# A change to a kernel

A Trainium2 kernel in Tile. Each change is traced through the code before it is run; then its result is given, and at the end why.

## The inputs

From the reference program:

~~~python
D_MODEL = 2048
BATCH = 1
SEQ = 256
DEPTH = 2
N_MIXERS = 4
HEAD_DIM = 128
N_SB_HEADS = D_MODEL // HEAD_DIM
N_FOX_HEADS = D_MODEL // HEAD_DIM
SWA_HEAD_DIM = 64
N_SWA_HEADS = D_MODEL // SWA_HEAD_DIM
N_SWA_KV_HEADS = N_SWA_HEADS // 8
WINDOW = 128
MLA_HEADS = D_MODEL // 128
Q_LORA = D_MODEL // 4
KV_LORA = D_MODEL // 8
QK_NOPE = 128
QK_ROPE = 64
V_HEAD = 128
ROPE_THETA = 10000.0
MEM_LEN = 256
MEM_HEADS = 4
MEM_HEAD_DIM = 128
D_FF = ((8 * D_MODEL // 3 + 255) // 256) * 256
CONV_WIDTH = 3
NUM_BUCKETS = 32
MAX_DISTANCE = 128
Q_BLOCK = 128
EPS = 1e-6
SB_W = N_SB_HEADS * HEAD_DIM
FOX_W = N_FOX_HEADS * HEAD_DIM
SWA_W = N_SWA_HEADS * SWA_HEAD_DIM
SWA_KV_W = N_SWA_KV_HEADS * SWA_HEAD_DIM
MLA_W = MLA_HEADS * V_HEAD
MEM_W = MEM_HEADS * MEM_HEAD_DIM
kernel_name = 'hybrid_interleaved_sb_fox_swa_mla'
~~~

The reference program's inputs, by name, type and shape:

~~~text
x: float32 [1, 256, 2048]
mem: float32 [1, 256, 2048]
positions: int32 [1, 256]
rel_bias: float32 [32, 32]
attn_norm: float32 [2, 2048]
mem_norm: float32 [2, 2048]
w_mem_kv: float32 [2, 2048, 1024]
ffn_norm: float32 [2, 2048]
ffn_w_up: float32 [2, 2048, 11264]
ffn_conv_w: float32 [2, 3, 11264]
ffn_conv_b: float32 [2, 11264]
ffn_w_down: float32 [2, 5632, 2048]
final_norm: float32 [2048]
sb_w_in: float32 [1, 2048, 6656]
sb_w_out: float32 [1, 2560, 2048]
fox_w_in: float32 [1, 2048, 6672]
fox_b_f: float32 [1, 16]
fox_w_out: float32 [1, 2560, 2048]
swa_w_in: float32 [0, 2048, 3072]
swa_sinks: float32 [0, 32]
swa_w_out: float32 [0, 2560, 2048]
mla_w_in: float32 [0, 2048, 1344]
mla_q_norm: float32 [0, 512]
mla_w_uq: float32 [0, 512, 3072]
mla_kv_norm: float32 [0, 256]
mla_w_ukv: float32 [0, 256, 4096]
mla_w_out: float32 [0, 2560, 2048]
~~~

## The kernel

This version passes the check below.

~~~python
from contextlib import ExitStack
import concourse.bass as bass
import concourse.tile as tile
from concourse import mybir
from concourse._compat import with_exitstack
from concourse.masks import make_identity
F32 = mybir.dt.float32
F32R = mybir.dt.float32r
BF16 = mybir.dt.bfloat16
AF = mybir.ActivationFunctionType
ALU = mybir.AluOpType
AX = mybir.AxisListType
P = 128
T = 256
HD = 128
MH = 4
EPS = 1e-6
SCALE = HD ** -0.5
NEG = -1e30
CW = 1024
def thirds(nf):
    a = (nf + 2) // 3
    b = (nf - a + 1) // 2
    return [a, b, nf - a - b]
class Trunk:
    def __init__(self, ctx, tc, a, out):
        self.tc, self.nc, self.a, self.out = tc, tc.nc, a, out
        self.KT = a["xT"].shape[1]
        self.NH = a["wq0"].shape[0]
        self.NF = a["wg0"].shape[0]
        pool = lambda n, b, **k: ctx.enter_context(tc.tile_pool(name=n, bufs=b, **k))
        self.cp = pool("const", 1)
        self.rawp = pool("raw", 5)
        self.whp = pool("wh", 3)
        self.wlp = pool("wl", 3)
        self.actp = pool("act", MH + max(self.NH, self.KT))
        self.vp = pool("v", 2)
        self.qkp = pool("qk", 2)
        self.tmp = pool("tmp", 8)
        self.smp = pool("soft", 3)
        self.sm = pool("small", 2)
        self.rp = pool("rp", 2)
        self.ps = pool("acc", 4, space=bass.MemoryType.PSUM)
        self.pm = pool("misc", 4, space=bass.MemoryType.PSUM)
        self.n = 0
    def nm(self, s):
        self.n += 1
        return f"{s}_{self.n}"
    def T_(self, n=384, dt=F32):
        return self.tmp.tile([P, 384], dt, tag="tmp", name=self.nm("t"))[:, :n]
    def bank(self, pool):
        tag = "acc" if pool is self.ps else "misc"
        return pool.tile([P, 512], F32, tag=tag, name=self.nm("ps"))
    def act_slot(self):
        return self.actp.tile([P, 2 * T], F32R, tag="act", name=self.nm("act"))
    def consts(self):
        nc, cp, a = self.nc, self.cp, self.a
        KT, NH = self.KT, self.NH
        def load(name, shape):
            t = cp.tile(shape, F32, tag=name, name=name)
            nc.scalar.dma_start(t, a[name])
            return t
        self.gains = load("gains", [P, 7, KT])
        self.cw = load("convw", [P, 2, 3, 2 * self.NF])
        self.cb = load("convb", [P, 2, 2 * self.NF])
        self.bf = load("bf", [P, NH])
        self.ident = cp.tile([P, P], F32, tag="ident", name="ident")
        make_identity(nc, self.ident)
        self.ones = cp.tile([P, P], F32, tag="ones", name="ones")
        nc.gpsimd.memset(self.ones, 1.0)
        self.mhalf = cp.tile([P, 2], F32, tag="mhalf", name="mhalf")
        nc.gpsimd.memset(self.mhalf, -0.5)
        self.identb = cp.tile([P, P], BF16, tag="identb", name="identb")
        nc.vector.tensor_copy(self.identb, self.ident)
        def tri(name, dt, op, inside, outside, cm, pat, base=0):
            t = self.T_(P)
            nc.gpsimd.memset(t, inside)
            nc.gpsimd.affine_select(out=t, in_=t, compare_op=op, fill=outside, base=base,
                                    pattern=[[pat, P]], channel_multiplier=cm)
            r = cp.tile([P, P], dt, tag=name, name=name)
            nc.vector.tensor_copy(r, t)
            return r
        self.negL = tri("negL", F32R, ALU.is_ge, -1.0, 0.0, 1, -1)
        self.mstrict = tri("mstrict", BF16, ALU.is_gt, 0.0, NEG, -1, 1)
        self.mcausal = tri("mcausal", BF16, ALU.is_ge, 0.0, NEG, 1, -1)
        self.U = tri("U", F32, ALU.is_ge, 1.0, 0.0, -1, 1)
        self.negones = cp.tile([P, P], F32R, tag="negones", name="negones")
        nc.vector.tensor_scalar(out=self.negones, in0=self.ones, scalar1=-1.0, scalar2=None, op0=ALU.mult)
        self.keep = cp.tile([P, 3, P], F32, tag="keep", name="keep")
        nc.gpsimd.memset(self.keep, 1.0)
        for b in (0, 2):
            nc.gpsimd.affine_select(out=self.keep[:, b, :], in_=self.keep[:, b, :], compare_op=ALU.is_gt,
                                    fill=0.0, base=0, pattern=[[1, P]], channel_multiplier=-1)
        self.sel = cp.tile([P, NH], BF16, tag="sel", name="sel")
        nc.gpsimd.memset(self.sel, 0.0)
        for b in (0, 32, 64):
            nc.gpsimd.affine_select(out=self.sel, in_=self.sel, compare_op=ALU.not_equal, fill=1.0,
                                    base=-b, pattern=[[-1, NH]], channel_multiplier=1)
    def stream(self, src):
        nc = self.nc
        n = src.shape[-1]
        raw = self.rawp.tile([P, CW], F32, tag="raw", name=self.nm("raw"))[:, :n]
        nc.sync.dma_start(raw, src)
        wh = self.whp.tile([P, CW], F32R, tag="wh", name=self.nm("wh"))[:, :n]
        wl = self.wlp.tile([P, CW], F32R, tag="wl", name=self.nm("wl"))[:, :n]
        nc.scalar.copy(wh, raw)
        nc.vector.tensor_tensor(out=wl, in0=raw, in1=wh.bitcast(F32), op=ALU.subtract)
        return wh, wl
    def mm(self, out, l, r, start=False, stop=False, **k):
        self.nc.tensor.matmul(out, l, r, start=start, stop=stop, **k)
    def mm3(self, out, lh, ll, rh, rl, start, stop, **k):
        self.mm(out, lh, rh, start, False, **k)
        self.mm(out, lh, rl, False, False, **k)
        self.mm(out, ll, rh, False, stop, **k)
    def colmm(self, ps, w, c0, acts, start, stop):
        wh, wl = w
        for i, x in enumerate(acts):
            s = slice((c0 + i) * P, (c0 + i + 1) * P)
            self.mm3(ps[:, :T], wh[:, s], wl[:, s], x[:, :T], x[:, T:],
                     start and i == 0, stop and i == len(acts) - 1)
    def col_job(self, src, acts):
        ps = self.bank(self.ps)
        per = CW // P
        for c in range(0, len(acts), per):
            part = acts[c:c + per]
            w = self.stream(src[:, c * P:(c + len(part)) * P])
            self.colmm(ps, w, 0, part, c == 0, c + per >= len(acts))
        return ps
    def row_job(self, src, acts):
        pss = [self.bank(self.ps) for _ in range(2)]
        for c in range(src.shape[0]):
            wh, wl = self.stream(src[c])
            for i in range(2):
                x = acts[2 * c + i]
                s = slice(i * 512, (i + 1) * 512)
                first = c == 0 and i == 0
                last = c == src.shape[0] - 1 and i == 1
                for b in range(2):
                    self.mm3(pss[b], x[:, b * P:(b + 1) * P], x[:, T + b * P:T + (b + 1) * P],
                             wh[:, s], wl[:, s], first, last)
        return pss
    def split(self, dst_h, dst_l, src):
        self.nc.scalar.copy(dst_h, src)
        self.nc.vector.tensor_tensor(out=dst_l, in0=src, in1=dst_h.bitcast(F32), op=ALU.subtract)
    def gain_split(self, dst, x, g):
        nc = self.nc
        nc.scalar.activation(dst[:, :T], x, AF.Copy, scale=g)
        nc.vector.scalar_tensor_tensor(out=dst[:, T:], in0=x, scalar=g, in1=dst[:, :T].bitcast(F32),
                                       op0=ALU.mult, op1=ALU.subtract)
    def add_square(self, ssq, x, first, pool=False):
        nc = self.nc
        sq = ssq if first else self.T_(T)
        if pool:
            nc.gpsimd.tensor_tensor(out=sq, in0=x, in1=x, op=ALU.mult)
        else:
            nc.scalar.activation(sq, x, AF.Square)
        if not first:
            eng = nc.gpsimd if pool else nc.vector
            eng.tensor_tensor(out=ssq, in0=ssq, in1=sq, op=ALU.add)
    def new_ssq(self):
        return self.rp.tile([P, T], F32, tag="ssq", name=self.nm("ssq"), bufs=1)
    def rnorm(self, ssq):
        nc = self.nc
        ps = self.bank(self.pm)
        for b in range(2):
            self.mm(ps[:, b:b + 1], ssq[:, b * P:(b + 1) * P], self.ones[:, 0:1], b == 0, b == 1,
                    skip_group_check=True)
        ms = self.sm.tile([P, 2], F32, tag="ms", name=self.nm("ms"))
        nc.vector.tensor_scalar(out=ms, in0=ps[:, 0:2], scalar1=1.0 / (self.KT * P), scalar2=EPS,
                                op0=ALU.mult, op1=ALU.add)
        rcol = self.sm.tile([P, 2], F32, tag="rcol", name=self.nm("rcol"))
        nc.gpsimd.tensor_tensor(out=rcol, in0=ms, in1=self.mhalf, op=ALU.pow)
        dg = self.T_(T)
        for b in range(2):
            nc.vector.tensor_scalar(out=dg[:, b * P:(b + 1) * P], in0=self.ident, scalar1=rcol[:, b:b + 1],
                                    scalar2=None, op0=ALU.mult)
        ps2 = self.bank(self.pm)
        self.mm(ps2[:, :T], self.ones, dg, True, True)
        rB = self.rp.tile([P, T], F32, tag="rB", name=self.nm("rB"))
        nc.scalar.copy(rB, ps2[:, :T])
        return rcol, rB
    def scaled_split(self, dst, ps, rB):
        t = self.T_(T)
        self.nc.vector.tensor_tensor(out=t, in0=ps[:, :T], in1=rB, op=ALU.mult)
        self.split(dst[:, :T], dst[:, T:], t)
    def row_split(self, dst, pss, rcol):
        nc = self.nc
        for b in range(2):
            s = rcol[:, b:b + 1]
            nc.scalar.activation(dst[:, b, 0], pss[b], AF.Copy, scale=s)
            nc.vector.scalar_tensor_tensor(out=dst[:, b, 1], in0=pss[b], scalar=s, in1=dst[:, b, 0].bitcast(F32),
                                           op0=ALU.mult, op1=ALU.subtract)
    def tri_values(self, v, hs, a_h, a_l):
        ps = self.bank(self.pm)
        self.mm3(ps[:, :T], v[:, 0, 0, hs], v[:, 0, 1, hs], a_h[:, :T], a_l[:, :T], True, True)
        self.mm3(ps[:, P:T], v[:, 1, 0, hs], v[:, 1, 1, hs], a_h[:, T:], a_l[:, T:], False, True,
                 skip_group_check=True)
        o = self.act_slot()
        self.split(o[:, :T], o[:, T:], ps[:, :T])
        return o
    def sb_head(self, q, k, v, hs):
        nc = self.nc
        z = self.bank(self.pm)
        self.mm3(z[:, :T], k[:, :P], k[:, T:T + P], q[:, :T], q[:, T:], True, True)
        self.mm3(z[:, T:384], k[:, P:T], k[:, T + P:], q[:, P:T], q[:, T + P:], False, True,
                 skip_group_check=True)
        zz = z[:, :384]
        e = self.T_()
        nc.scalar.activation(e, zz, AF.Abs)
        nc.scalar.activation(e, e, AF.Exp, scale=-1.0)
        nc.scalar.activation(e, e, AF.Ln, bias=1.0)
        sp = self.T_()
        nc.vector.scalar_tensor_tensor(out=sp, in0=zz, scalar=0.0, in1=e, op0=ALU.max, op1=ALU.add)
        nc.vector.tensor_tensor(out=sp, in0=sp, in1=self.keep.rearrange("p a b -> p (a b)"), op=ALU.mult)
        sh, sl = self.T_(dt=F32R), self.T_(dt=F32R)
        self.split(sh, sl, sp)
        kw = dict(stop=True, skip_group_check=True)
        for s in (sh, sl):
            self.mm(z[:, :T], self.negL, s[:, :T], **kw)
            self.mm(z[:, P:T], self.negones, s[:, T:], **kw)
            self.mm(z[:, T:384], self.negL, s[:, T:], **kw)
        self.mm(z[:, :P], self.identb, self.mstrict, **kw)
        self.mm(z[:, T:384], self.identb, self.mstrict, **kw)
        w = self.T_()
        nc.scalar.activation(w, zz, AF.Exp)
        ah, al = self.T_(dt=F32R), self.T_(dt=F32R)
        self.split(ah, al, w)
        return self.tri_values(v, hs, ah, al)
    def softmax(self, ps, parts):
        nc = self.nc
        w = self.smp.tile([P, 512], F32, tag="sm", name=self.nm("sm"))
        nmx = self.sm.tile([P, 2], F32, tag="nmx", name=self.nm("nmx"))
        den = self.sm.tile([P, 2], F32, tag="den", name=self.nm("den"))
        for i, s in enumerate(parts):
            nc.vector.tensor_reduce(out=nmx[:, i:i + 1], in_=ps[:, s], axis=AX.X, op=ALU.max, negate=True)
            nc.scalar.activation(w[:, s], ps[:, s], AF.Exp, bias=nmx[:, i:i + 1], accum_out=den[:, i:i + 1])
        rec = self.sm.tile([P, 2], F32, tag="rec", name=self.nm("rec"))
        nc.vector.reciprocal(rec, den)
        for i, s in enumerate(parts):
            nc.vector.tensor_scalar(out=w[:, s], in0=w[:, s], scalar1=rec[:, i:i + 1], scalar2=None, op0=ALU.mult)
        return w
    def fox_gates(self, xg, rcol):
        nc = self.nc
        KT, NH = self.KT, self.NH
        n = KT * NH
        raw = self.rawp.tile([P, CW], F32, tag="raw", name="wfraw")[:, :n].rearrange("p (k h) -> p k h", h=NH)
        nc.sync.dma_start(raw, self.a["wf"])
        wf = self.whp.tile([P, CW], F32R, tag="wh", name="wf")[:, :2 * n].rearrange("p (k a h) -> p k a h", a=2, h=NH)
        nc.scalar.copy(wf[:, :, 0, :], raw)
        nc.vector.tensor_tensor(out=wf[:, :, 1, :], in0=raw, in1=wf[:, :, 0, :].bitcast(F32),
                                op=ALU.subtract)
        ps = self.bank(self.pm)
        W = 2 * NH
        for k in range(KT):
            for b in range(2):
                self.mm(ps[:, b * W:(b + 1) * W], xg[k][:, b * P:(b + 1) * P],
                        wf[:, k].rearrange("p a h -> p (a h)"), k == 0 and b == 0, False, skip_group_check=True)
                self.mm(ps[:, b * W:b * W + NH], xg[k][:, T + b * P:T + (b + 1) * P], wf[:, k, 0, :],
                        False, k == KT - 1 and b == 1, skip_group_check=True)
        pv = ps[:, :2 * W].rearrange("p (b a h) -> p b a h", b=2, a=2)
        low = self.sm.tile([P, 2, NH], F32, tag="flow", name="flow")
        nc.scalar.copy(low, pv[:, :, 1, :])
        f = self.sm.tile([P, 2, NH], F32, tag="f", name="f")
        nc.vector.tensor_tensor(out=f, in0=pv[:, :, 0, :], in1=low, op=ALU.add)
        for b in range(2):
            nc.vector.scalar_tensor_tensor(out=f[:, b], in0=f[:, b], scalar=rcol[:, b:b + 1], in1=self.bf,
                                           op0=ALU.mult, op1=ALU.add)
        e = self.sm.tile([P, 2, NH], F32, tag="fe", name="fe")
        nc.scalar.activation(e, f, AF.Abs)
        nc.scalar.activation(e, e, AF.Exp, scale=-1.0)
        nc.scalar.activation(e, e, AF.Ln, bias=1.0)
        nc.vector.scalar_tensor_tensor(out=low, in0=f, scalar=0.0, in1=f, op0=ALU.max, op1=ALU.subtract)
        nc.vector.tensor_tensor(out=e, in0=e, in1=low, op=ALU.add)
        spf = self.T_(T).rearrange("p (b r) -> p b r", b=2)
        nc.gpsimd.memset(spf, 0.0)
        for r in (0, 32, 64):
            nc.vector.tensor_copy(spf[:, :, r:r + NH], e)
        ps = self.bank(self.pm)
        self.mm(ps[:, :P], spf[:, 0], self.U, True, True)
        self.mm(ps[:, P:T], spf[:, 0], self.ones, False, False, skip_group_check=True)
        self.mm(ps[:, P:T], spf[:, 1], self.U, False, True, skip_group_check=True)
        c = self.T_(T)
        nc.scalar.copy(c, ps[:, :T])
        parts = [self.tmp.tile([P, 2 * 384], BF16, tag="tmp", name=f"cpart{i}")[:, :T] for i in range(2)]
        self.c3 = self.cp.tile([P, T], BF16, tag="c3", name="c3")
        rest = self.T_(T)
        nc.vector.tensor_copy(parts[0], c)
        nc.vector.tensor_tensor(out=rest, in0=c, in1=parts[0], op=ALU.subtract)
        nc.vector.tensor_copy(parts[1], rest)
        nc.vector.tensor_tensor(out=self.c3, in0=rest, in1=parts[1], op=ALU.subtract)
        nc.vector.tensor_copy(self.c3[0:32], parts[0][0:32])
        nc.vector.tensor_copy(self.c3[32:64], parts[1][32:64])
        self.n3 = self.cp.tile([P, T], BF16, tag="n3", name="n3")
        nc.vector.tensor_scalar(out=self.n3, in0=self.c3, scalar1=-1.0, scalar2=None, op0=ALU.mult)
    def fox_head(self, q, k, v, hs, h):
        nc = self.nc
        s = self.bank(self.pm)
        kw = dict(stop=True, skip_group_check=True)
        q0 = slice(0, P)
        self.mm3(s[:, :T], q[:, P:T], q[:, T + P:], k[:, :T], k[:, T:], True, True)
        self.mm3(s[:, T:384], q[:, :P], q[:, T:T + P], k[:, :P], k[:, T:T + P], False, **kw)
        c3, n3, sel = self.c3, self.n3, self.sel[:, h:h + 1].to_broadcast([P, P])
        for j in range(2):
            self.mm(s[:, j * P:(j + 1) * P], n3[:, P:T], sel, **kw)
        self.mm(s[:, T:384], n3[:, q0], sel, **kw)
        self.mm(s[:, :T], sel, c3, **kw)
        self.mm(s[:, T:384], sel, c3[:, q0], **kw)
        self.mm(s[:, P:T], self.identb, self.mcausal, **kw)
        self.mm(s[:, T:384], self.identb, self.mcausal, **kw)
        w = self.softmax(s, [slice(0, T), slice(T, 384)])
        pt = self.bank(self.pm)
        for dst, src in ((0, 2), (1, 0), (2, 1)):
            nc.tensor.transpose(pt[:, dst * P:(dst + 1) * P], w[:, src * P:(src + 1) * P], self.ident)
        ph, pl = self.T_(dt=F32R), self.T_(dt=F32R)
        self.split(ph, pl, pt[:, :384])
        return self.tri_values(v, hs, ph, pl)
    def mem_head(self, q, h):
        nc = self.nc
        s = self.bank(self.pm)
        k = self.memk[h]
        for b in range(2):
            self.mm3(s[:, b * T:(b + 1) * T], q[:, b * P:(b + 1) * P], q[:, T + b * P:T + (b + 1) * P],
                     k[:, :T], k[:, T:], b == 0, True, skip_group_check=b == 1)
        w = self.softmax(s, [slice(0, T), slice(T, 512)])
        pt = self.bank(self.pm)
        for m in range(2):
            for b in range(2):
                nc.tensor.transpose(pt[:, m * T + b * P:m * T + (b + 1) * P],
                                    w[:, b * T + m * P:b * T + (m + 1) * P], self.ident)
        ph = self.smp.tile([P, 512], F32R, tag="sm", name=self.nm("ph"))
        pl = self.smp.tile([P, 512], F32R, tag="sm", name=self.nm("pl"))
        self.split(ph, pl, pt)
        ps = self.bank(self.pm)
        hs = slice(h * HD, (h + 1) * HD)
        for m in range(2):
            self.mm3(ps[:, :T], self.memv[:, m, 0, hs], self.memv[:, m, 1, hs],
                     ph[:, m * T:(m + 1) * T], pl[:, m * T:(m + 1) * T], m == 0, m == 1)
        o = self.act_slot()
        self.split(o[:, :T], o[:, T:], ps[:, :T])
        return o
    def mem_kv(self, l):
        nc, a, KT = self.nc, self.a, self.KT
        xm = []
        ssq = None
        if l == 0:
            ssq = self.new_ssq()
        for k in range(KT):
            if k % 4 == 0:
                raw = self.rawp.tile([P, CW], F32, tag="raw", name=self.nm("raw"))
                nc.sync.dma_start(raw, a["memT"][:, k:k + 4, :].rearrange("p a t -> p (a t)"))
            src = raw[:, (k % 4) * T:(k % 4 + 1) * T]
            t = self.act_slot()
            self.gain_split(t, src, self.gains[:, 2 + l, k:k + 1])
            if l == 0:
                self.add_square(ssq, src, k == 0, pool=True)
            xm.append(t)
        if l == 0:
            rcol, rB = self.rnorm(ssq)
            self.mrcol = self.cp.tile([P, 2], F32, tag="mrcol", name="mrcol")
            self.mrB = self.cp.tile([P, T], F32, tag="mrB", name="mrB")
            nc.vector.tensor_copy(self.mrcol, rcol)
            nc.vector.tensor_copy(self.mrB, rB)
        self.memk = []
        for h in range(MH):
            ps = self.col_job(a[f"wmk{l}"][h], xm)
            t = self.cp.tile([P, 2 * T], F32R, tag=f"memk{h}", name=self.nm("memk"))
            self.scaled_split(t, ps, self.mrB)
            self.memk.append(t)
        pss = self.row_job(a[f"wmv{l}"], xm)
        self.memv = self.cp.tile([P, 2, 2, 512], F32R, tag="memv", name=self.nm("memv"))
        self.row_split(self.memv, pss, self.mrcol)
    def mixer(self, l, ssq):
        nc, a = self.nc, self.a
        xg = self.xg
        os_, om = [], []
        for g in range(self.NH // 4):
            pss = self.row_job(a[f"wv{l}"][g], xg)
            if g == 0:
                rcol, rB = self.rnorm(ssq)
                rBs = self.rp.tile([P, T], F32, tag="rBs", name=self.nm("rBs"), bufs=1)
                nc.vector.tensor_scalar(out=rBs, in0=rB, scalar1=SCALE, scalar2=None, op0=ALU.mult)
                if l == 1:
                    self.fox_gates(xg, rcol)
            v = self.vp.tile([P, 2, 2, 512], F32R, tag="v", name=self.nm("v"))
            self.row_split(v, pss, rcol)
            for i in range(4):
                h = 4 * g + i
                hs = slice(i * HD, (i + 1) * HD)
                q = self.qkp.tile([P, 2 * T], F32R, tag="q", name=self.nm("q"))
                k = self.qkp.tile([P, 2 * T], F32R, tag="k", name=self.nm("k"))
                self.scaled_split(q, self.col_job(a[f"wq{l}"][h], xg), rBs)
                self.scaled_split(k, self.col_job(a[f"wk{l}"][h], xg), rB)
                os_.append(self.sb_head(q, k, v, hs) if l == 0 else self.fox_head(q, k, v, hs, h))
            if g == 0:
                self.mem_kv(l)
            if g == min(1, self.NH // 4 - 1):
                for h in range(MH):
                    q = self.qkp.tile([P, 2 * T], F32R, tag="q", name=self.nm("q"))
                    self.scaled_split(q, self.col_job(a[f"wqm{l}"][h], xg), rBs)
                    om.append(self.mem_head(q, h))
        return os_, om
    def project(self, parts, done):
        nc = self.nc
        for n0 in range(0, self.KT, 4):
            pss = [self.bank(self.ps) for _ in range(4)]
            for i, (src, per, acts) in enumerate(parts):
                for j in range(0, 4, per):
                    w = self.stream(src(n0 + j))
                    for m in range(per):
                        self.colmm(pss[j + m], w, m * len(acts), acts, i == 0, i == len(parts) - 1)
                        if i == len(parts) - 1:
                            x = self.x[:, n0 + j + m]
                            nc.vector.tensor_tensor(out=x, in0=pss[j + m][:, :T], in1=x, op=ALU.add)
                            done(n0 + j + m)
    def next_norm(self, g):
        ssq = self.new_ssq()
        def done(n):
            self.gain_split(self.xg[n], self.x[:, n], self.gains[:, g, n:n + 1])
            self.add_square(ssq, self.x[:, n], n == 0)
        return ssq, done
    def final_norm(self):
        ssq = self.new_ssq()
        def done(n):
            self.add_square(ssq, self.x[:, n], n == 0)
        return ssq, done
    def ffn_conv(self, ps, rB, l, j):
        nc = self.nc
        u, c = self.T_(T), self.T_(T)
        nc.vector.tensor_tensor(out=u, in0=ps[:, :T], in1=rB, op=ALU.mult)
        w = lambda t: self.cw[:, l, t, j:j + 1]
        nc.scalar.activation(c, u, AF.Identity, scale=w(2), bias=self.cb[:, l, j:j + 1])
        nc.vector.scalar_tensor_tensor(out=c[:, 1:], in0=u[:, :T - 1], scalar=w(1), in1=c[:, 1:],
                                       op0=ALU.mult, op1=ALU.add)
        nc.vector.scalar_tensor_tensor(out=c[:, 2:], in0=u[:, :T - 2], scalar=w(0), in1=c[:, 2:],
                                       op0=ALU.mult, op1=ALU.add)
        return c
    def ffn_up(self, l, j, rn):
        nc, a = self.nc, self.a
        pg = self.col_job(a[f"wg{l}"][j], self.xg)
        if not rn:
            rn.append(self.rnorm(self.ffn_ssq)[1])
        rB = rn[0]
        s = self.ffn_conv(pg, rB, l, j)
        nc.scalar.activation(s, s, AF.Silu)
        pv = self.col_job(a[f"wu{l}"][j], self.xg)
        c = self.ffn_conv(pv, rB, l, self.NF + j)
        nc.vector.tensor_tensor(out=c, in0=c, in1=s, op=ALU.mult)
        h = self.act_slot()
        self.split(h[:, :T], h[:, T:], c)
        return h
    def ffn(self, l, done):
        a = self.a
        rn, hid = [], []
        lo = 0
        for t, n in enumerate(thirds(self.NF)):
            end = min(lo + n + 2, self.NF)
            while len(hid) < end:
                hid.append(self.ffn_up(l, len(hid), rn))
            acts = hid[lo:lo + n]
            c = min((n + 1) // 2, CW // P)
            src = a[f"wd{l}{t}"]
            self.project([(lambda m: src[m][:, :c * P], 1, acts[:c]),
                          (lambda m: src[m][:, c * P:], 1, acts[c:])],
                         done if t == 2 else (lambda m: None))
            lo += n
    def run(self):
        nc, a, KT = self.nc, self.a, self.KT
        self.x = self.cp.tile([P, KT, T], F32, tag="x", name="x")
        self.xgbuf = self.cp.tile([P, KT, 2 * T], F32R, tag="xg", name="xg")
        self.xg = [self.xgbuf[:, k] for k in range(KT)]
        self.consts()
        ssq = self.new_ssq()
        for k in range(0, KT, 4):
            nc.sync.dma_start(self.x[:, k:k + 4], a["xT"][:, k:k + 4])
        for k in range(KT):
            self.gain_split(self.xg[k], self.x[:, k], self.gains[:, 0, k:k + 1])
        for k in range(KT):
            self.add_square(ssq, self.x[:, k], k == 0, pool=True)
        half = min(8, self.NH)
        for l in range(2):
            os_, om = self.mixer(l, ssq)
            self.ffn_ssq, done = self.next_norm(4 + l)
            wo, wom = a[f"wo{l}"], a[f"wom{l}"]
            parts = [(lambda n: wo[n][:, :half * P], 1, os_[:half]),
                     (lambda n: wom[n // 2], 2, om)]
            if self.NH > half:
                parts.append((lambda n: wo[n][:, half * P:], 1, os_[half:]))
            self.project(parts, done)
            ssq, done = self.next_norm(1) if l == 0 else self.final_norm()
            self.ffn(l, done)
        _, rB = self.rnorm(ssq)
        for n0 in range(0, KT, 4):
            for n in range(n0, n0 + 4):
                nc.vector.scalar_tensor_tensor(out=self.x[:, n], in0=self.x[:, n], scalar=self.gains[:, 6, n:n + 1],
                                               in1=rB, op0=ALU.mult, op1=ALU.mult)
            nc.sync.dma_start(self.out[:, n0:n0 + 4], self.x[:, n0:n0 + 4])
@with_exitstack
def trunk_kernel(ctx, tc, arrays, out):
    Trunk(ctx, tc, arrays, out).run()
def pack(i):
    import numpy as np
    f = {k: np.asarray(v) for k, v in i.items()}
    D = f["x"].shape[-1]
    KT = D // P
    NH = D // HD
    FF = f["ffn_w_down"].shape[1]
    NF = FF // P
    MW = MH * HD
    def cols(w):
        K, N = w.shape
        return np.ascontiguousarray(w.reshape(K // P, P, N // P, P).transpose(2, 1, 0, 3)).reshape(N // P, P, K)
    def rows(w):
        K, N = w.shape
        t = w.reshape(K // (2 * P), 2, P, N // 512, 512).transpose(3, 0, 2, 1, 4)
        return np.ascontiguousarray(t).reshape(N // 512, K // (2 * P), P, 1024)
    def act(x):
        return np.ascontiguousarray(x[0].T.reshape(KT, P, T).transpose(1, 0, 2))
    def vec(g):
        return g.reshape(g.shape[:-1] + (-1, P))
    o = {"xT": act(f["x"]), "memT": act(f["mem"])}
    g = np.concatenate([f["attn_norm"], f["mem_norm"], f["ffn_norm"], f["final_norm"][None]])
    o["gains"] = np.ascontiguousarray(vec(g).transpose(2, 0, 1))
    o["convw"] = np.ascontiguousarray(vec(f["ffn_conv_w"]).transpose(3, 0, 1, 2))
    o["convb"] = np.ascontiguousarray(vec(f["ffn_conv_b"]).transpose(2, 0, 1))
    o["bf"] = np.ascontiguousarray(np.broadcast_to(f["fox_b_f"], (P, NH)))
    fox = f["fox_w_in"][0]
    o["wf"] = np.ascontiguousarray(fox[:, 3 * D:3 * D + NH].reshape(KT, P, NH).transpose(1, 0, 2))
    for l, (w, wo, qm) in enumerate(((f["sb_w_in"][0], f["sb_w_out"][0], 3 * D),
                                     (fox, f["fox_w_out"][0], 3 * D + NH))):
        o[f"wq{l}"] = cols(w[:, :D])
        o[f"wk{l}"] = cols(w[:, D:2 * D])
        o[f"wv{l}"] = rows(w[:, 2 * D:3 * D])
        o[f"wqm{l}"] = cols(w[:, qm:qm + MW])
        kv = f["w_mem_kv"][l]
        o[f"wmk{l}"] = cols(kv[:, :MW])
        o[f"wmv{l}"] = rows(kv[:, MW:])[0]
        o[f"wo{l}"] = cols(wo[:D])
        m = cols(wo[D:])
        o[f"wom{l}"] = np.ascontiguousarray(m.reshape(KT // 2, 2, P, MW).transpose(0, 2, 1, 3)).reshape(KT // 2, P, 2 * MW)
        up = f["ffn_w_up"][l]
        o[f"wg{l}"] = cols(up[:, :FF])
        o[f"wu{l}"] = cols(up[:, FF:])
        lo = 0
        for t, n in enumerate(thirds(NF)):
            o[f"wd{l}{t}"] = cols(f["ffn_w_down"][l][lo * P:(lo + n) * P])
            lo += n
    return o
def kernel(**inputs):
    import numpy as np
    import concourse.bacc as bacc
    from concourse.bass_utils import run_bass_kernel_spmd
    arrays = pack(inputs)
    nc = bacc.Bacc("TRN2", target_bir_lowering=False, num_devices=1)
    aps = {k: nc.dram_tensor(f"in_{k}", v.shape, mybir.dt.from_np(v.dtype), kind="ExternalInput").ap()
           for k, v in arrays.items()}
    shape = arrays["xT"].shape
    out = nc.dram_tensor("out_y", shape, F32, kind="ExternalOutput").ap()
    with tile.TileContext(nc) as tc:
        trunk_kernel(tc, aps, out)
    r = run_bass_kernel_spmd(nc, [{f"in_{k}": v for k, v in arrays.items()}], core_ids=[0])
    y = r.results[0]["out_y"]
    KT = shape[1]
    return np.ascontiguousarray(y.transpose(1, 0, 2).reshape(KT * P, T).T)[None]
~~~

## The check

Each version is built for the chip and then run in the instruction-level simulator with its race detector on. The run must end, and the outputs must be finite and agree with the reference within bounds. A version can fail by a data race, a semaphore race, a deadlock, NaN or inf, wrong values, a read of memory that it has not written, or a refusal by the build. The simulator fills memory that was never written with NaN and refuses most reads of bytes that still belong to an earlier tile. Tile gives a tile its slot at its first write; tiles of one tag take their slots in the order in which the code first writes them, while other ready work may be reordered; a deadlock over slots is found when the kernel is built.

## Change 1, to the kernel above

~~~diff
--- before.py
+++ after.py
@@ -43,6 +43,9 @@
         self.ps = pool("acc", 4, space=bass.MemoryType.PSUM)
         self.pm = pool("misc", 4, space=bass.MemoryType.PSUM)
         self.n = 0
+        self.last = None
+        self.bg = []
+        self.gates = False
     def nm(self, s):
         self.n += 1
         return f"{s}_{self.n}"
@@ -106,8 +109,32 @@
         nc.scalar.copy(wh, raw)
         nc.vector.tensor_tensor(out=wl, in0=raw, in1=wh.bitcast(F32), op=ALU.subtract)
         return wh, wl
+    def pin(self, ins):
+        if self.last is not None:
+            self.tc.add_manual_dep(ins.ins, self.last,
+                                   mybir.DependencyInfo(mybir.DependencyClass.NoSync, mybir.DependencyReason.DATA),
+                                   reason="order")
+        self.last = ins.ins.name
     def mm(self, out, l, r, start=False, stop=False, **k):
-        self.nc.tensor.matmul(out, l, r, start=start, stop=stop, **k)
+        self.pin(self.nc.tensor.matmul(out, l, r, start=start, stop=stop, **k))
+    def transpose(self, out, x):
+        self.pin(self.nc.tensor.transpose(out, x, self.ident))
+    def spawn(self, gen, delay=0):
+        self.bg.append([delay, gen])
+    def tick(self):
+        for job in list(self.bg):
+            job[0] -= 1
+            if job[0] < 0:
+                try:
+                    job[0] += next(job[1])
+                except StopIteration:
+                    self.bg.remove(job)
+    def need(self, res, n):
+        while len(res) < n:
+            self.tick()
+    def drain(self):
+        while self.bg:
+            self.tick()
     def mm3(self, out, lh, ll, rh, rl, start, stop, **k):
         self.mm(out, lh, rh, start, False, **k)
         self.mm(out, lh, rl, False, False, **k)
@@ -118,6 +145,7 @@
             s = slice((c0 + i) * P, (c0 + i + 1) * P)
             self.mm3(ps[:, :T], wh[:, s], wl[:, s], x[:, :T], x[:, T:],
                      start and i == 0, stop and i == len(acts) - 1)
+        self.tick()
     def col_job(self, src, acts):
         ps = self.bank(self.ps)
         per = CW // P
@@ -138,6 +166,7 @@
                 for b in range(2):
                     self.mm3(pss[b], x[:, b * P:(b + 1) * P], x[:, T + b * P:T + (b + 1) * P],
                              wh[:, s], wl[:, s], first, last)
+            self.tick()
         return pss
     def split(self, dst_h, dst_l, src):
         self.nc.scalar.copy(dst_h, src)
@@ -159,7 +188,7 @@
             eng.tensor_tensor(out=ssq, in0=ssq, in1=sq, op=ALU.add)
     def new_ssq(self):
         return self.rp.tile([P, T], F32, tag="ssq", name=self.nm("ssq"), bufs=1)
-    def rnorm(self, ssq):
+    def rnorm(self, ssq, res, scaled=False):
         nc = self.nc
         ps = self.bank(self.pm)
         for b in range(2):
@@ -174,11 +203,16 @@
         for b in range(2):
             nc.vector.tensor_scalar(out=dg[:, b * P:(b + 1) * P], in0=self.ident, scalar1=rcol[:, b:b + 1],
                                     scalar2=None, op0=ALU.mult)
+        yield 0
         ps2 = self.bank(self.pm)
         self.mm(ps2[:, :T], self.ones, dg, True, True)
         rB = self.rp.tile([P, T], F32, tag="rB", name=self.nm("rB"))
         nc.scalar.copy(rB, ps2[:, :T])
-        return rcol, rB
+        res.extend([rcol, rB])
+        if scaled:
+            rBs = self.rp.tile([P, T], F32, tag="rBs", name=self.nm("rBs"), bufs=1)
+            nc.vector.tensor_scalar(out=rBs, in0=rB, scalar1=SCALE, scalar2=None, op0=ALU.mult)
+            res.append(rBs)
     def scaled_split(self, dst, ps, rB):
         t = self.T_(T)
         self.nc.vector.tensor_tensor(out=t, in0=ps[:, :T], in1=rB, op=ALU.mult)
@@ -190,15 +224,13 @@
             nc.scalar.activation(dst[:, b, 0], pss[b], AF.Copy, scale=s)
             nc.vector.scalar_tensor_tensor(out=dst[:, b, 1], in0=pss[b], scalar=s, in1=dst[:, b, 0].bitcast(F32),
                                            op0=ALU.mult, op1=ALU.subtract)
-    def tri_values(self, v, hs, a_h, a_l):
+    def tri_values(self, v, hs, a_h, a_l, o):
         ps = self.bank(self.pm)
         self.mm3(ps[:, :T], v[:, 0, 0, hs], v[:, 0, 1, hs], a_h[:, :T], a_l[:, :T], True, True)
         self.mm3(ps[:, P:T], v[:, 1, 0, hs], v[:, 1, 1, hs], a_h[:, T:], a_l[:, T:], False, True,
                  skip_group_check=True)
-        o = self.act_slot()
         self.split(o[:, :T], o[:, T:], ps[:, :T])
-        return o
-    def sb_head(self, q, k, v, hs):
+    def sb_head(self, q, k, v, hs, o):
         nc = self.nc
         z = self.bank(self.pm)
         self.mm3(z[:, :T], k[:, :P], k[:, T:T + P], q[:, :T], q[:, T:], True, True)
@@ -214,6 +246,7 @@
         nc.vector.tensor_tensor(out=sp, in0=sp, in1=self.keep.rearrange("p a b -> p (a b)"), op=ALU.mult)
         sh, sl = self.T_(dt=F32R), self.T_(dt=F32R)
         self.split(sh, sl, sp)
+        yield 2
         kw = dict(stop=True, skip_group_check=True)
         for s in (sh, sl):
             self.mm(z[:, :T], self.negL, s[:, :T], **kw)
@@ -225,7 +258,8 @@
         nc.scalar.activation(w, zz, AF.Exp)
         ah, al = self.T_(dt=F32R), self.T_(dt=F32R)
         self.split(ah, al, w)
-        return self.tri_values(v, hs, ah, al)
+        yield 1
+        self.tri_values(v, hs, ah, al, o)
     def softmax(self, ps, parts):
         nc = self.nc
         w = self.smp.tile([P, 512], F32, tag="sm", name=self.nm("sm"))
@@ -251,6 +285,7 @@
                                 op=ALU.subtract)
         ps = self.bank(self.pm)
         W = 2 * NH
+        yield 0
         for k in range(KT):
             for b in range(2):
                 self.mm(ps[:, b * W:(b + 1) * W], xg[k][:, b * P:(b + 1) * P],
@@ -275,6 +310,7 @@
         nc.gpsimd.memset(spf, 0.0)
         for r in (0, 32, 64):
             nc.vector.tensor_copy(spf[:, :, r:r + NH], e)
+        yield 1
         ps = self.bank(self.pm)
         self.mm(ps[:, :P], spf[:, 0], self.U, True, True)
         self.mm(ps[:, P:T], spf[:, 0], self.ones, False, False, skip_group_check=True)
@@ -292,8 +328,11 @@
         nc.vector.tensor_copy(self.c3[32:64], parts[1][32:64])
         self.n3 = self.cp.tile([P, T], BF16, tag="n3", name="n3")
         nc.vector.tensor_scalar(out=self.n3, in0=self.c3, scalar1=-1.0, scalar2=None, op0=ALU.mult)
-    def fox_head(self, q, k, v, hs, h):
-        nc = self.nc
+        self.gates = True
+    def fox_head(self, q, k, v, hs, h, o):
+        nc = self.nc
+        while not self.gates:
+            yield 0
         s = self.bank(self.pm)
         kw = dict(stop=True, skip_group_check=True)
         q0 = slice(0, P)
@@ -308,13 +347,15 @@
         self.mm(s[:, P:T], self.identb, self.mcausal, **kw)
         self.mm(s[:, T:384], self.identb, self.mcausal, **kw)
         w = self.softmax(s, [slice(0, T), slice(T, 384)])
+        yield 2
         pt = self.bank(self.pm)
         for dst, src in ((0, 2), (1, 0), (2, 1)):
-            nc.tensor.transpose(pt[:, dst * P:(dst + 1) * P], w[:, src * P:(src + 1) * P], self.ident)
+            self.transpose(pt[:, dst * P:(dst + 1) * P], w[:, src * P:(src + 1) * P])
         ph, pl = self.T_(dt=F32R), self.T_(dt=F32R)
         self.split(ph, pl, pt[:, :384])
-        return self.tri_values(v, hs, ph, pl)
-    def mem_head(self, q, h):
+        yield 1
+        self.tri_values(v, hs, ph, pl, o)
+    def mem_head(self, q, h, o):
         nc = self.nc
         s = self.bank(self.pm)
         k = self.memk[h]
@@ -322,28 +363,26 @@
             self.mm3(s[:, b * T:(b + 1) * T], q[:, b * P:(b + 1) * P], q[:, T + b * P:T + (b + 1) * P],
                      k[:, :T], k[:, T:], b == 0, True, skip_group_check=b == 1)
         w = self.softmax(s, [slice(0, T), slice(T, 512)])
+        yield 2
         pt = self.bank(self.pm)
         for m in range(2):
             for b in range(2):
-                nc.tensor.transpose(pt[:, m * T + b * P:m * T + (b + 1) * P],
-                                    w[:, b * T + m * P:b * T + (m + 1) * P], self.ident)
+                self.transpose(pt[:, m * T + b * P:m * T + (b + 1) * P], w[:, b * T + m * P:b * T + (m + 1) * P])
         ph = self.smp.tile([P, 512], F32R, tag="sm", name=self.nm("ph"))
         pl = self.smp.tile([P, 512], F32R, tag="sm", name=self.nm("pl"))
         self.split(ph, pl, pt)
+        yield 1
         ps = self.bank(self.pm)
         hs = slice(h * HD, (h + 1) * HD)
         for m in range(2):
             self.mm3(ps[:, :T], self.memv[:, m, 0, hs], self.memv[:, m, 1, hs],
                      ph[:, m * T:(m + 1) * T], pl[:, m * T:(m + 1) * T], m == 0, m == 1)
-        o = self.act_slot()
         self.split(o[:, :T], o[:, T:], ps[:, :T])
-        return o
-    def mem_kv(self, l):
+    def mem_load(self, l, xm):
         nc, a, KT = self.nc, self.a, self.KT
-        xm = []
         ssq = None
         if l == 0:
-            ssq = self.new_ssq()
+            ssq = self.rp.tile([P, T], F32, tag="rBs", name="mssq", bufs=1)
         for k in range(KT):
             if k % 4 == 0:
                 raw = self.rawp.tile([P, CW], F32, tag="raw", name=self.nm("raw"))
@@ -354,12 +393,21 @@
             if l == 0:
                 self.add_square(ssq, src, k == 0, pool=True)
             xm.append(t)
+            if k % 2:
+                yield 0
         if l == 0:
-            rcol, rB = self.rnorm(ssq)
+            res = []
+            yield from self.rnorm(ssq, res)
+            rcol, rB = res
             self.mrcol = self.cp.tile([P, 2], F32, tag="mrcol", name="mrcol")
             self.mrB = self.cp.tile([P, T], F32, tag="mrB", name="mrB")
             nc.vector.tensor_copy(self.mrcol, rcol)
             nc.vector.tensor_copy(self.mrB, rB)
+        xm.append(None)
+    def mem_kv(self, l, xm):
+        a = self.a
+        self.need(xm, self.KT + 1)
+        xm = xm[:self.KT]
         self.memk = []
         for h in range(MH):
             ps = self.col_job(a[f"wmk{l}"][h], xm)
@@ -370,17 +418,16 @@
         self.memv = self.cp.tile([P, 2, 2, 512], F32R, tag="memv", name=self.nm("memv"))
         self.row_split(self.memv, pss, self.mrcol)
     def mixer(self, l, ssq):
-        nc, a = self.nc, self.a
-        xg = self.xg
-        os_, om = [], []
+        a, xg = self.a, self.xg
+        os_, om, xm, res = [], [], [], []
+        self.spawn(self.rnorm(ssq, res, True))
+        self.spawn(self.mem_load(l, xm), 3)
         for g in range(self.NH // 4):
             pss = self.row_job(a[f"wv{l}"][g], xg)
-            if g == 0:
-                rcol, rB = self.rnorm(ssq)
-                rBs = self.rp.tile([P, T], F32, tag="rBs", name=self.nm("rBs"), bufs=1)
-                nc.vector.tensor_scalar(out=rBs, in0=rB, scalar1=SCALE, scalar2=None, op0=ALU.mult)
-                if l == 1:
-                    self.fox_gates(xg, rcol)
+            self.need(res, 3)
+            rcol, rB, rBs = res
+            if l == 1 and g == 0:
+                self.spawn(self.fox_gates(xg, rcol))
             v = self.vp.tile([P, 2, 2, 512], F32R, tag="v", name=self.nm("v"))
             self.row_split(v, pss, rcol)
             for i in range(4):
@@ -390,20 +437,26 @@
                 k = self.qkp.tile([P, 2 * T], F32R, tag="k", name=self.nm("k"))
                 self.scaled_split(q, self.col_job(a[f"wq{l}"][h], xg), rBs)
                 self.scaled_split(k, self.col_job(a[f"wk{l}"][h], xg), rB)
-                os_.append(self.sb_head(q, k, v, hs) if l == 0 else self.fox_head(q, k, v, hs, h))
+                o = self.act_slot()
+                os_.append(o)
+                self.spawn(self.sb_head(q, k, v, hs, o) if l == 0 else self.fox_head(q, k, v, hs, h, o))
             if g == 0:
-                self.mem_kv(l)
+                self.mem_kv(l, xm)
             if g == min(1, self.NH // 4 - 1):
                 for h in range(MH):
                     q = self.qkp.tile([P, 2 * T], F32R, tag="q", name=self.nm("q"))
                     self.scaled_split(q, self.col_job(a[f"wqm{l}"][h], xg), rBs)
-                    om.append(self.mem_head(q, h))
+                    o = self.act_slot()
+                    om.append(o)
+                    self.spawn(self.mem_head(q, h, o))
         return os_, om
     def project(self, parts, done):
         nc = self.nc
         for n0 in range(0, self.KT, 4):
             pss = [self.bank(self.ps) for _ in range(4)]
             for i, (src, per, acts) in enumerate(parts):
+                if i == len(parts) - 1:
+                    self.drain()
                 for j in range(0, 4, per):
                     w = self.stream(src(n0 + j))
                     for m in range(per):
@@ -437,9 +490,8 @@
     def ffn_up(self, l, j, rn):
         nc, a = self.nc, self.a
         pg = self.col_job(a[f"wg{l}"][j], self.xg)
-        if not rn:
-            rn.append(self.rnorm(self.ffn_ssq)[1])
-        rB = rn[0]
+        self.need(rn, 2)
+        rB = rn[1]
         s = self.ffn_conv(pg, rB, l, j)
         nc.scalar.activation(s, s, AF.Silu)
         pv = self.col_job(a[f"wu{l}"][j], self.xg)
@@ -451,6 +503,7 @@
     def ffn(self, l, done):
         a = self.a
         rn, hid = [], []
+        self.spawn(self.rnorm(self.ffn_ssq, rn))
         lo = 0
         for t, n in enumerate(thirds(self.NF)):
             end = min(lo + n + 2, self.NF)
@@ -470,8 +523,8 @@
         self.xg = [self.xgbuf[:, k] for k in range(KT)]
         self.consts()
         ssq = self.new_ssq()
-        for k in range(0, KT, 4):
-            nc.sync.dma_start(self.x[:, k:k + 4], a["xT"][:, k:k + 4])
+        for k in range(0, KT, 2):
+            nc.sync.dma_start(self.x[:, k:k + 2], a["xT"][:, k:k + 2])
         for k in range(KT):
             self.gain_split(self.xg[k], self.x[:, k], self.gains[:, 0, k:k + 1])
         for k in range(KT):
@@ -488,7 +541,10 @@
             self.project(parts, done)
             ssq, done = self.next_norm(1) if l == 0 else self.final_norm()
             self.ffn(l, done)
-        _, rB = self.rnorm(ssq)
+        res = []
+        self.spawn(self.rnorm(ssq, res))
+        self.drain()
+        rB = res[1]
         for n0 in range(0, KT, 4):
             for n in range(n0, n0 + 4):
                 nc.vector.scalar_tensor_tensor(out=self.x[:, n], in0=self.x[:, n], scalar=self.gains[:, 6, n:n + 1],
~~~

### Trace

1. Hunks in diff order.
 - `__init__`: adds `last`, `bg`, `gates`; no memory.
 - `pin`, `mm`, `transpose`: each TensorE instruction gets a NoSync edge to the one traced before it.
 - `spawn`, `tick`, `need`, `drain`: a list of generators advanced from `colmm` and `row_job`.
 - `rnorm`: becomes a generator with one `yield 0`; results go to `res`; optionally writes `rBs` (pool `rp`, tag `rBs`, `bufs=1`).
 - `tri_values`, `sb_head`, `fox_head`, `mem_head`: take `o` (tag `act`) as an argument and yield 2, then 1.
 - `fox_gates`: yields 0, then 1, sets `gates`.
 - `mem_load`: split from `mem_kv`; at layer 0 its sum of squares `mssq` is `[P, T]` in `rp`, tag `rBs`, `bufs=1`.
 - `mem_kv`: waits in Python for `KT + 1` entries.
 - `mixer`: spawns `rnorm` and `mem_load` with delay 3.
 - `project`: `drain()` before its last part. `ffn`, `ffn_up`: spawn `rnorm`, read `rn[1]`.
 - `run`: input DMAs of 2 tiles instead of 4; the final norm is spawned and drained.

2. Pinning. `self.tc.add_manual_dep(ins.ins, self.last, ...)` ties each matmul or transpose to its predecessor in traced order. The direction is from the new instruction to the name of the older one. The language's example has the same argument form (instruction, then name). The consequence is that TensorE work cannot be reordered around a blocked matmul. No edge alone makes a cycle, since traced order is a chain; any cycle must come from a slot whose release lies later in that chain.

3. Tick arithmetic. A job with delay 0: tick 1 makes `job[0]` -1, so it runs. A head yields 2 and stands at 1; tick 2 gives 0; tick 3 gives -1, so it runs and yields 1, standing at 0; tick 4 finishes it. `rnorm`: tick 1 runs to `yield 0` and stands at -1; tick 2 runs the rest. A delay of 3 counts 2, 1, 0 on ticks 1 to 3 and first runs on tick 4. No generator calls `colmm` or `row_job`, so `tick` is never reentered.

4. Heads against q, k and misc. A `col_job` has 16 acts, `per` = 8, so 2 ticks; q plus k give 4. Head h, spawned after its k, ends on the fourth tick, before head h+1 is spawned. q and k are read only in the first segment and have 2 slots each. z is live in `misc` from tick 1 to tick 3, then `tri_values` takes one more of 4 banks. Foreground work uses `acc` banks only, so nothing collides there.

5. Are os_ or om read before they are written? Parts are `os_[:8]`, `om`, `os_[8:]`; `drain()` comes at i == 2. The om heads are spawned at g = 1, and groups 2 and 3 give 2 × (8 + 16) = 48 ticks, well over 4. Heads 0 to 7 are finished by then too. Head 15 finishes within `project` or its drain, ahead of the third part. Closed.

6. `act` slots: `MH + max(16, 16)` = 20. During g = 0 there are 16 xm tiles and 4 outputs, 20 in all. The xm tiles are last read by the `wmv` row job inside `mem_kv`, before any group 1 output is written. Later 16 + 4 = 20. In the ffn NF = 44, thirds 15, 15, 14, at most 17 live. This fits.

7. `sm` slots, 3. mem heads are spawned 2 ticks apart. On A's tick 3 it writes ph and pl, having read w in its transposes; then B writes its w into the freed slot. On the next tick A finishes, before B's ph and pl. Closed by the list order of `tick`.

8. fox_gates: spawned after `row_job`, it runs on ticks 1, 2 and 3, since -1 + 0, -2 + 1 leave it negative. `gates` is true before head 0 is spawned on tick 4. `wf` holds one of 3 `wh` slots for one tick, with a single stream between. No trouble.

9. Tag `rBs`. Two different tiles now share a single slot at layer 0. Question: which is first written, and is it finished before the other needs the slot?
 - The first `row_job` runs `for c in range(src.shape[0])`, 2048 / 256 = 8 trips, one tick each.
 - c = 0, tick 1: `rnorm` up to `yield 0`; `mem_load` counter 2.
 - c = 1, tick 2: `rnorm` resumes and, `scaled` being True, writes `nc.vector.tensor_scalar(out=rBs, ...)`. rBs takes the only slot. Counter 1.
 - c = 2, tick 3: counter 0.
 - c = 3, tick 4: `mem_load` starts; k = 0 calls `add_square(ssq, src, True, pool=True)`, whose gpsimd multiply is the first write of `mssq`. It needs the `rBs` slot.
 Readers of rBs: `self.scaled_split(q, self.col_job(a[f"wq{l}"][h], xg), rBs)` for h = 0 to 15, plus four `wqm` queries. The last is h = 15 in g = 3, far later in code. The release depends on all accessors, so the slot is not free until then.

10. Can those readers run first, leaving `mssq` merely late? `mssq` feeds the matmul `self.mm(ps[:, b:b + 1], ssq[...], self.ones[:, 0:1], ...)` in the memory `rnorm`. Ticks 4 to 11 load 16 tiles, two per tick, and the matmul is traced on tick 12, inside head 0's column jobs or so (8 ticks of `row_job`, then 2 each for q and k: tick 12 is the end of head 0's k). By `pin`, every later TensorE instruction waits behind it, including h = 1's q matmuls. Their `scaled_split` reads rBs. Thus mssq waits for rBs's release, that waits for the q of h = 15, whose matmuls wait for the matmul on mssq. The circle is closed by `pin`, and separately by data: `memk` needs `mrB`, and the pinned mem_head matmuls read it.

11. Could `mssq` get the slot before rBs through reordering? Tiles of one tag are first written in code order, and rBs's write (tick 2) comes before mssq's (tick 4). The order is fixed in Python and does not vary with timing.

12. Remaining places. The final `rnorm` is drained before `res[1]`; in `ffn_up`, the `wg` job gives 2 ticks, so `rn` has 2 entries. The ssq tag: its reader `rnorm` is traced before the next `new_ssq` is written. The 2-tile input DMAs cover k = 0..15 exactly. None of these adds a fault.

13. Weighing. The one fault found is the shared single `rBs` slot at layer 0, with a live tile whose last reads depend through TensorE's chain on the tile waiting for it. It holds on every schedule and is met when slots are assigned at build. The forecast is a slot deadlock.

Verdict before the run: it deadlocks (chance of passing: 4 in 100).

### Result

The version deadlocked.

~~~text
DeadlockException: Deadlock detected!
Tile mssq_333 (needed by I-339, InstTensorTensor from kernel.py::183) is waiting for a slot of tag 'rBs' of pool 'rp' (bufs=1); all of that tag's slots are held by rBs_35_295.
Tile t_75_467 (needed by I-468, InstTensorTensor from kernel.py::183) is waiting for a slot of tag 'tmp' of pool 'tmp' (bufs=8); all of that tag's slots are held by t_45_343, t_50_367, t_52_373, t_58_399, t_60_405, t_65_429, t_67_435, t_73_461.
Tile wh_138_796 (needed by I-798, InstTensorCopy from kernel.py::109) is waiting for a slot of tag 'wh' of pool 'wh' (bufs=3); all of that tag's slots are held by wh_117_661, wh_127_717, wh_132_752.
Tile raw_154_889 (needed by I-890, InstDMACopy from kernel.py::106) is waiting for a slot of tag 'raw' of pool 'raw' (bufs=5); all of that tag's slots are held by raw_137_794, raw_146_841, raw_42_334, raw_71_456, raw_90_550.
If the tiles on a line above must be live at the same time, raise bufs= for their tag or give some of them another tag.
  line 614, in kernel: with tile.TileContext(nc) as tc:
~~~

## Trying a fix

Steps 9 to 11 found it: mssq_333 waits for the one 'rBs' slot, held by rBs_35_295. The tmp, wh and raw lines are likely the backlog. `mssq` needs a slot free by tick 4; tag `mrB` supplies one, its own tile being written only after `mssq` is read.

~~~diff
--- before.py
+++ after.py
@@ -383,5 +383,5 @@
         ssq = None
         if l == 0:
-            ssq = self.rp.tile([P, T], F32, tag="rBs", name="mssq", bufs=1)
+            ssq = self.cp.tile([P, T], F32, tag="mrB", name="mssq")
         for k in range(KT):
             if k % 4 == 0:
~~~

The `const` slot of tag `mrB` is empty at tick 4, and `mssq` is last read by the two matmuls that open the memory `rnorm`. `self.mrB` is copied from a result of those matmuls, so its wait runs forward and adds no cycle. Shape and dtype match, so SBUF use does not grow. The remaining risk is a second fault hidden by the build failure, in the pinned order or the `tmp` slots; counted in traced order, the tags fit. Chance of passing: 90 in 100.

The patched version passed the check.

The run confirms that with `mssq` on tag `mrB` the build finds no deadlock and the outputs agree; the patched version was not run on a chip. The patch cures the fault for the check. It gives up no overlap and no part of the change: `self.mrB` already had to wait for the matmuls that read `mssq`. That the `tmp`, `wh` and `raw` lines were backlog fits their being gone.

## Why change 1 failed

The rule comes from the check's text: tiles of one tag are first written in the order of the code. With `bufs=1`, the earlier tile must therefore be able to reach its last reader without the later one. Before the change the memory sum came from `self.new_ssq()`, under tag `ssq`, whose previous tile `rnorm`'s matmuls had already read, and `rBs` had its tag to itself.

On a chip. The build stops while the instructions are being ordered, so no program exists and nothing reaches a chip.

The trace in hindsight. The forecast was right, by the real cause. Step 9 decided it, with tick 2 for `rBs` against tick 4 for `mssq`; step 10 closed the circle through tick 12, which recounts as 8 + 2 + 2. Step 1 puts `tri_values` among the functions that yield 2, then 1; it takes `o` but has no `yield`, and runs inside its caller's last segment, as step 4 counts it. The reason that step 10 gives for a closure "separately by data" is incomplete: by data alone `mem_head`'s matmuls do not hold the q splits back; that takes `pin` again, or slots. A closure without `pin` does exist, through slots that the step does not name. Each `scaled_split` also takes a `tmp` tile. The eight `tmp` holders in the message match the squares of k = 1 to 8, whose adds wait for `mssq`, and `t_75_467` matches the square of k = 9, traced on tick 8. Head 0's q split writes its `tmp` tile after tick 10, behind that one in code order, so it cannot run and `rBs` is never released. The `memk` splits do need `mrB` as well, and until they run they keep all four `acc` banks from the q jobs of later groups. The pass of the patched version, which moves only `mssq`, agrees with the closed doubts about the `act`, `sm` and `misc` slots and about `fox_gates`. A build without `pin` was not run.

To carry over. When a computation is moved into a background job and its tile is given another tile's `bufs=1` tag, list first writes by tick and find the earlier tile's last reader. If that reader cannot run until the later tile is written, whether by data, by pinned order or through another tag's slots, the slots deadlock; a pinned matmul on the later tile, traced before the matmuls that feed that reader, is one such case.
